# A change to a kernel

A Trainium2 kernel in raw Bass. Each change is traced through the code before it is run; then its result is given, and at the end why.

## The inputs

From the reference program:

~~~python
D_MODEL = 1024
BATCH = 1
SEQ = 128
DEPTH = 2
DEC_BATCH = 1
DEC_SEQ = 512
PAST_LEN = 128
GRID_W = 64
HEAD_DIM = 64
A_HEADS = 8
A_KV_HEADS = 2
B_HEADS = 8
NA_ROWS = 8
NA_COLS = 16
Q_BLOCK = 128
ROPE_THETA = 10000.0
D_INNER = 2 * D_MODEL
SSD_HEAD_DIM = 64
SSD_HEADS = D_INNER // SSD_HEAD_DIM
SSD_GROUPS = 4
SSD_STATE = 128
SSD_CONV = 5
SSD_CHUNK = 128
D_FF = 2816
N_MOD = 9
N_ATTN_LAYERS = (DEPTH + 1) // 2
N_SSD_LAYERS = DEPTH // 2
EPS = 1e-6
A_Q = A_HEADS * HEAD_DIM
A_KV = A_KV_HEADS * HEAD_DIM
B_W = B_HEADS * HEAD_DIM
ATTN_IN = A_Q + 2 * A_KV + 3 * B_W
ATTN_OUT = A_Q + B_W
SSD_BC = SSD_GROUPS * SSD_STATE
SSD_CONV_DIM = D_INNER + 2 * SSD_BC
SSD_IN = D_INNER + SSD_CONV_DIM + 2 * SSD_HEADS
kernel_name = "hybrid_flow_gqa_natten_ssd_macaron"
~~~

The reference program's inputs, by name, type and shape:

~~~text
x_prompt: float32 [1, 128, 1024]
x_sample: float32 [1, 512, 1024]
cache_attn_k: float32 [1, 1, 128, 2, 64]
cache_attn_v: float32 [1, 1, 128, 2, 64]
cache_na_k: float32 [1, 1, 128, 8, 64]
cache_na_v: float32 [1, 1, 128, 8, 64]
state_ssd_fwd: float32 [1, 1, 32, 64, 128]
state_ssd_bwd: float32 [1, 1, 32, 64, 128]
c: float32 [1, 1024]
c_ctx: float32 [1024]
w_mod: float32 [2, 1024, 9216]
b_mod: float32 [2, 9216]
norm_pre: float32 [2, 3, 1024]
norm_post: float32 [2, 3, 1024]
ffn_w_gate: float32 [2, 2, 1024, 2816]
ffn_w_up: float32 [2, 2, 1024, 2816]
ffn_w_down: float32 [2, 2, 2816, 1024]
attn_w_in: float32 [1, 1024, 2304]
attn_w_out: float32 [1, 1024, 1024]
attn_q_norm: float32 [1, 64]
attn_k_norm: float32 [1, 64]
na_rpb: float32 [1, 8, 15, 31]
ssd_w_in: float32 [1, 1024, 5184]
ssd_conv_w: float32 [1, 5, 3072]
ssd_conv_b: float32 [1, 3072]
ssd_dt_bias: float32 [1, 64]
ssd_a_log: float32 [1, 2, 32]
ssd_d: float32 [1, 32]
ssd_norm: float32 [1, 2048]
ssd_w_out: float32 [1, 2048, 1024]
~~~

## The kernel

This version passes the check below. Parts that the changes do not touch are left out, as marked.

~~~python
import concourse.bass as bass
from concourse import mybir
from contextlib import ExitStack
import numpy as np
F32 = mybir.dt.float32
F32R = mybir.dt.float32r
ACT = mybir.ActivationFunctionType
ALU = mybir.AluOpType
AXX = mybir.AxisListType.X
D = 1024
KD = D // 128
CTX, LAT = 128, 512
T = CTX + LAT
C = T // 2
# ... lines 15 to 22 left out
HD = 64
# ... lines 24 to 37 left out
class Unit:
    def __init__(self, p, n, hs, place):
        self.p, self.n, self.hs, self.place = p, n, hs, place
# ... lines 41 to 53 left out
def units_of(phases):
# ... lines 55 to 70 left out
    for i, u in enumerate(units):
# ... lines 72 to 76 left out
        u.before = [tenant[b] for b in u.banks if b in tenant]
# ... lines 78 to 94 left out
        self.eng, self.sem, self.n = eng, sem, 0
# ... lines 96 to 107 left out
        self.i, self.kind, self.t, self.b = i, kind, t, b
# ... lines 109 to 116 left out
def attention_jobs():
# ... lines 118 to 122 left out
    for job in jobs:
        job.g0 = n
        job.before = []
        for q in range(len(job.groups)):
            job.before.append(tenant.get(q))
# ... lines 128 to 131 left out
def build(nc, d, subs):
# ... lines 133 to 141 left out
    for u in units:
        if not u.place[0] and u.p.name in ("guA", "guB", "dnA") and u.u > FIRST:
# ... lines 144 to 148 left out
    with ctx:
        def sb(name, shape, dt=F32):
            return ctx.enter_context(nc.sbuf_tensor(name, shape, dt))
        def sem(name):
            return ctx.enter_context(nc.semaphore(name))
# ... lines 154 to 161 left out
        rb = sb("rb", [128, 2, C])
# ... lines 163 to 168 left out
        ones = sb("ones", [128, 128])
        eps = sb("eps", [128, 1])
        tick = sb("tick", [128, 3])
        mraw = sb("mraw", [128, 2, D])
# ... lines 173 to 182 left out
        sc = (at("sc0", [128, D], 2 * HB), at("sc1", [128, D], 89600))
# ... lines 184 to 194 left out
        sqb = at("sqb", [128, 2, T], 76288)
        rsb = at("rsb", [128, 2, T], 81408)
        ptr = (at("ptr", [128, 2 * T], 86528), nbuf[:, 0:2 * T])
        turned = at("turned", [128, LAT], 86528)
        tb = (mraw[:, :, :].rearrange("p a b -> p (a b)")[:, 0:6 * 256], at("tb", [128, 6 * 256], 35840))
        def at_m(name, shape, off, dt=F32):
            return nc.alloc_sbuf_tensor_at(name, shape, dt, offset=M0 + off)
        wfirst = at("wfirst", [128, 6, KD * 256], 0)
        first_rows = at("first_rows", [128, 2, 256], 49152)
        cond_cols = at("cond_cols", [128, KD * 32 + 2], 51200)
        pick = cond_cols[:, KD * 32:KD * 32 + 2]
        cond_rows = mraw[:, :, :].rearrange("p a b -> p (a b)")
        xs = at("xs", [128, XT + BCT, T], 0)
        zb = at("zb", [128, 4, T], 51200)
        pad = at("pad", [128, 2, T + 8], 61440)
        cv = at("cv", [128, 2, T + 4], 66624)
        yh = at("yh", [128, KD, T], 40960, F32R)
        yl = at("yl", [128, KD, T], 0, F32R)
        dtt = at("dtt", [128, BLK, 64], 83968)
        da = at("da", [128, BLK, 64], 85248)
        wdt = at("wdt", [128, 2, BLK, 32], 86528)
        cd = at("cd", [128, BLK, 64], 87808)
        dtr = at("dtr", [128, T], 89088)
        cw = at("cw", [128, 24, 6], 91648)
        svec = at("svec", [128, 2 * XT + 64 + 1], 92224)
        dvec, gvec, arow, dtb = svec[:, 0:XT], svec[:, XT:2 * XT], svec[:, 32:96], svec[:, 96:97]
        scst = at("scst", [128, 2 * 128 + 12], 82016)
        tmask, hmask, kmask = scst[:, 0:256].rearrange("p (w l) -> p w l", w=2), scst[:, 256:264], scst[:, 264:268]
        mflat = mraw[:, :, :].rearrange("p a b -> p (a b)")
        tri = mflat[:, 1280:1792].rearrange("p (k l) -> p k l", k=4)
        neg, ex, up = at("neg", [128, T], 71776), at("ex", [128, T], 74336), at("up", [128, T], 76896)
        sp_max, sp_ln = nbuf[:, T:2 * T], nbuf[:, 2 * T:3 * T]
        ec = at("ec", [128, 2, BLK, 32], 89088)
        lndt = at("lndt", [128, BLK, 64], 90368)
        cols_a = mflat[:, 0:1280].rearrange("p (j r) -> p j r", j=BLK)
        cols_d = nbuf[:, T:3 * T].rearrange("p (j r) -> p j r", j=BLK)
        hi_rows = nbuf[:, 0:T]
        lk = at("lk", [128, 2, T], 71776, F32R)
        rk_rows = at("rk_rows", [128, 2, T], 76896)
        third = (by_name["soutA", 4].u0 + 2) % SPLITS
        rk = (wh[:, third, 0:1024], wl[:, third, 0:1024])
        identr = wh[:, third, 1024:1152]
        tmaskr = wh[:, third, 1152:1408].rearrange("p (w l) -> p w l", w=2)
        em = mraw
        toff = at("toff", [128, 2, 1024], 61440)
        so = at("so", [128, 4, 512], 61440)
        btok = at("btok", [128, 512], 69632)
        sq4 = at("sq4", [128, 512], 93696)
        xtok = nbuf[:, 0:1024].rearrange("p (b c) -> p b c", b=2)
        ssq = nbuf[:, 1024:1024 + T]
        rflat = raw[:, :, :].rearrange("p a b -> p (a b)")
# ... lines 246 to 251 stand in the diff
        st = sb("st", [128, 4, 4, 2])
        P = ctx.enter_context(nc.psum_tensor("P", [128, 8, 512], F32))
        arrived = [sem("arrived0"), sem("arrived1")]
        marrived = [sem("marrived0"), sem("marrived1")]
        in_sem = sem("in_sem")
        x_in = [sem("x_in0"), sem("x_in1")]
        rows_in = sem("rows_in")
        cols_in = sem("cols_in")
        cond_spread = sem("cond_spread")
        cols_silu = sem("cols_silu")
        first_in = [sem("first_in%d" % k) for k in range(KD)]
        first_sum = sem("first_sum")
        first_cp = sem("first_cp")
        first_tr = sem("first_tr")
        first_mod = sem("first_mod")
        x_even = sem("x_even")
        x_odd = sem("x_odd")
        x_pair = sem("x_pair")
        hi_done = sem("hi_done")
        lo_done = sem("lo_done")
        unit_done = sem("unit_done")
        freed = {"dve": sem("freed_dve"), "act": sem("freed_act")}
        mod_mac = sem("mod_mac")
        consts = sem("consts")
        sc_in = sem("sc_in")
        silu_c = sem("silu_c")
        own = sem("own")
        sg_done = sem("sg_done")
        hh_done = sem("hh_done")
        h_ready = sem("h_ready")
        sq_done = [sem("sq_done0"), sem("sq_done1")]
        ssq_add = [sem("ssq_add0"), sem("ssq_add1")]
        sq_sum = [sem("sq_sum0"), sem("sq_sum1")]
# ... lines 285 to 290 stand in the diff
        xn_ready = [sem("xn_ready0"), sem("xn_ready1")]
        fac_ready = sem("fac_ready")
        fac_done = sem("fac_done")
        end_fac = sem("end_fac")
        log_in = sem("log_in")
        g_sq = sem("g_sq")
        g_add = sem("g_add")
        g_tot = sem("g_tot")
        g_eps = sem("g_eps")
        g_var = [sem("g_var0"), sem("g_var1")]
        attn_in = sem("attn_in")
        at_free = sem("at_free")
        tb_in = [sem("tb_in0"), sem("tb_in1")]
        kv_out = sem("kv_out")
        hq_sq = sem("hq_sq")
        hq_sum = sem("hq_sum")
        hq_log = sem("hq_log")
        hq_root = sem("hq_root")
        hq_norm = sem("hq_norm")
        rot_done = sem("rot_done")
        roped = sem("roped")
        va_tr = sem("va_tr")
        v_tr = sem("v_tr")
        v_cp = sem("v_cp")
        rc_done = sem("rc_done")
        qk_done = sem("qk_done")
        nm_done = sem("nm_done")
        p_done = sem("p_done")
        pn_done = sem("pn_done")
        tr_done = sem("tr_done")
        ptr_done = sem("ptr_done")
        pv_done = sem("pv_done")
        o_hi = sem("o_hi")
        o_done = sem("o_done")
        ssd_in = sem("ssd_in")
        st_in = sem("st_in")
        st_out = [sem("st_out%d" % i) for i in range(4)]
        z_scaled = sem("z_scaled")
        z_out = [sem("z_out%d" % i) for i in range(4)]
        z_back = [sem("z_back0"), sem("z_back1")]
        pad_done = sem("pad_done")
        conv_step = sem("conv_step")
        conv_done = sem("conv_done")
        xs_done = sem("xs_done")
        sp_dve = sem("sp_dve")
        sp_act = sem("sp_act")
        dt_tr = sem("dt_tr")
        dt_floor = sem("dt_floor")
        da_done = sem("da_done")
        ln_done = sem("ln_done")
        dec_sum = sem("dec_sum")
        dec_exp = sem("dec_exp")
# ... lines 343 to 379 left out
            return P[:, u.banks[0]:u.banks[0] + 2, 0:C] if len(u.hs) == 2 else P[:, u.banks[0], 0:C]
        def tokens(ap, u):
            return two(ap) if len(u.hs) == 2 else half(ap, u.hs[0])
        def half(ap, h):
            return ap[:, C * h:C * h + C]
        def bc_last(ap, n):
            return ap.rearrange("p (a o) -> p a o", o=1).to_broadcast([ap.shape[0], ap.shape[1], n])
        def bc_mid(ap, n):
            return ap.rearrange("p (o b) -> p o b", o=1).to_broadcast([ap.shape[0], n, ap.shape[1]])
        def chunk(j):
            return slice(128 * j, 128 * j + 128)
        def flat(s):
            return P[:, 2 * s:2 * s + 2, :].rearrange("p b c -> p (b c)")
        def score(job):
            if job.kind == "gl":
                return P[:, 0:4, :].rearrange("p (a b) c -> p a (b c)", a=2)[:, :, 0:T]
            b = 2 * (job.i % 2)
            return P[:, b:b + 2, 0:job.n]
        def maxima(job, h):
            return 2 * job.i + h + 1 if job.kind == "gl" else GLOBALS + job.i + 1
        def out_bank(job):
            return 7 if job.kind == "gl" else 6 + job.i % 2
        def y_bank(i):
            return 7 if ITEMS[i][0] == BLK - 1 and i % 2 else 6
        def grid(ap):
            return ap.rearrange("p (r c) -> p r c", c=64)
        def grid_columns(ap):
            return ap.rearrange("p (c r) -> p r c", r=8)
        def queries(ap, job):
            t0 = CTX + 128 * job.b if job.kind in ("gl", "nl") else 0
            return ap[:, t0:t0 + 128]
        PRE, POST = 0, 1
        def norm_no(kind, s):
            return 2 * s + kind
        def norm_bank(kind, s, h):
            return 4 + h if kind == PRE and s == 0 else 6 if kind == POST else 7
        def norm_total(kind, s, h):
            return P[:, norm_bank(kind, s, h), 0:C]
        def norm_before(kind, s, h):
            if h and not (kind == PRE and s == 0):
                return kind, s, 0
            if kind == POST:
                return (POST, s - 1, 1) if s else (PRE, 0, 1)
            return None if s == 0 else (PRE, s - 1, 1 if s > 1 else 0)
        ADDED = {PRE: (), POST: (1, 2, 3, 4, 5, 6)}
        DIRECT = {PRE: tuple(range(KD)), POST: (7,)}
        def added_before(kind, s):
            return 6 * s
        def direct_before(kind, s):
            return 7 * (s - 1) + (7 if kind else 0)
        def squares_before(kind, s):
            return KD * (norm_no(kind, s) - 1)
# ... lines 432 to 437 stand in the diff
        SQUARES = {0: {2: (0, 1, 2, 3), 3: (4, 5, 6, 7)}, 1: {2: (0, 1), 3: (2, 3), 4: (4, 5), 5: (6, 7)}}
# ... lines 439 to 446 stand in the diff
                for c in range(2):
                    sp.dma_start(sc[c][:, :], d["cond"][c]).then_inc(sc_in, 16)
            def load_mod(t):
                if t >= FIRST_MODS + 2:
                    sp.wait_ge(mod_mac, made(t - 1))
                sp.dma_start(mraw[:, t % 2, :], d["wmod"][t]).then_inc(marrived[t % 2], 16)
            def load_unit(u):
                if u.u >= 2:
                    sp.wait_ge(lo_done, u.u - 1)
                sp.dma_start(raw[:, u.u % 2, 0:u.p.nk * 128], d[u.p.w][u.p.w0 + u.n]).then_inc(arrived[u.u % 2], 16)
            def load_first(k):
                if k == 6:
                    sp.wait_ge(cond_spread, 4)
                if k == 7:
                    sp.wait_ge(first_sum, 1)
                dst = mraw[:, :, :].rearrange("p a b -> p (a b)") if k == 6 else wfirst[:, k % 7, :]
                sp.dma_start(dst, d["wfirst"][k]).then_inc(first_in[k], 16)
            def load_x(h):
                sp.dma_start(x[:, 4 * h:4 * h + 4, :], d["x"][:, 4 * h:4 * h + 4, :]).then_inc(x_in[h], 16)
            sp.dma_start(cond_cols[:, :], d["cond_cols"]).then_inc(cols_in, 16)
            sp.dma_start(cond_rows[0:1, :], d["cond_rows"]).then_inc(rows_in, 16)
            load_x(0)
            load_x(1)
            load_unit(units[0])
            load_unit(units[1])
            load_first(0)
            for dst, src in ((bmod[:, :, :], d["bmod"]), (npre[:, :, :, :], d["npre"]),
                             (npost[:, :, :, :], d["npost"]), (cst[:, :], d["cst"])):
                sp.dma_start(dst, src).then_inc(in_sem, 16)
            load_first(1)
            load_first(2)
            load_unit(units[2])
            for k in range(3, KD):
                load_first(k)
            def attention_inputs(p):
                sp.wait_ge(unit_done, p.u0)
                for dst, src in ((gqk[:, :], d["gqk"]), (kc[:, :, :], d["kc"]),
                                 (vc[:, :], d["vc"]), (trig[:, :, :], d["trig"])):
                    sp.dma_start(dst, src).then_inc(attn_in, 16)
            def ssd_inputs(p):
                sp.wait_ge(unit_done, p.u0)
                sp.wait_ge(mod_mac, made(2 * MT))
                for dst, src in ((tri[:, :, :], d["tri"]), (cw[:, :, :], d["cw"]), (svec[:, :], d["svec"]), (scst[:, :], d["scst"])):
                    sp.dma_start(dst, src).then_inc(ssd_in, 16)
            def ssd_states(p):
                sp.wait_ge(unit_done, p.u0)
                sp.dma_start(sbw[:, 3, :], d["s0"][1]).then_inc(st_in, 16)
                sp.dma_start(sf[:, :], d["s0"][0]).then_inc(st_in, 16)
                sp.wait_ge(lo_done, p.u0 + 2)
                for b in range(4):
                    sp.wait_ge(z_out[b], 16 * len(z_units[b::4]))
# ... lines 498 to 537 left out
        def _(pool):
            G = nc.gpsimd
            def add_square(kind, s, h, k):
                i = added_before(kind, s) + ADDED[kind].index(k)
                pool.wait_ge(sq_done[h], squares_before(kind, s) + k + 1)
                if k != ADDED[kind][0]:
                    pool.wait_ge(ssq_add[h], i)
                G.tensor_tensor(sq_slot(h, 0), sq_slot(h, 0), sq_slot(h, k), ALU.add).then_inc(ssq_add[h], 1)
# ... lines 546 to 580 left out
                pool.wait_ge(st_in, 32)
                pool.wait_ge(dec_exp, 2)
                for g in range(GROUPS):
                    faded(g)
                blocks(0, 0)
                blocks(0, 1)
                for i in range(-1, len(ITEMS)):
                    nxt = i + 1
                    if nxt < len(ITEMS):
                        both(nxt, 0)
                        if ITEMS[nxt][0]:
                            offs(nxt)
                        both(nxt, 1)
                    if i >= 1:
                        squares(i - 1)
                    if nxt < len(ITEMS):
                        j, g = ITEMS[nxt]
                        if g % 2 and j + 1 < BLK:
                            blocks(j + 1, g // 2)
                squares(len(ITEMS) - 1)
            def window(s, place, s_next):
                where, i = place
                if where == "L0" and 2 <= i:
                    add_square(POST, s, 0, i - 1)
                if where == "L1" and 2 <= i:
                    add_square(POST, s, 1, i - 1)
                if where == "L1" and s_next is not None:
                    for k in SQUARES[0].get(i, ()):
                        if k in ADDED[PRE]:
                            add_square(PRE, s_next, 0, k)
            for h in range(2):
                for k in ADDED[PRE]:
                    add_square(PRE, 0, h, k)
            for u in units:
                s = u.p.s
                if u.place[0] in ("L0", "L1"):
                    window(s, u.place, s + 1 if s < last_sub else None)
                if u.place[0] == "F0" and s:
                    for k in SQUARES[1].get(u.place[1], ()):
                        if k in ADDED[PRE]:
                            add_square(PRE, s, 1, k)
                if u.p.name == "sx" and u.u == u.p.u1 - 1:
                    scan()
        @block.scalar
        def _(act):
            def high(u):
                act.wait_ge(arrived[u.u % 2], 16 * (u.u // 2 + 1))
                if u.u >= SPLITS:
                    act.wait_ge(unit_done, u.u - SPLITS + 1)
                n = u.p.nk * 128
                nc.scalar.copy(wh[:, u.u % SPLITS, 0:n], raw[:, u.u % 2, 0:n]).then_inc(hi_done, 1)
            def square(kind, s, h, k):
# ... lines 633 to 638 stand in the diff
                elif k - 2 in ADDED[kind]:
                    act.wait_ge(ssq_add[h], added_before(kind, s) + ADDED[kind].index(k - 2) + 1)
                elif k - 2 in DIRECT[kind]:
                    act.wait_ge(sq_sum[h], direct_before(kind, s) + DIRECT[kind].index(k - 2) + 1)
                src = x if kind == PRE else ft
                nc.scalar.square(sq_slot(h, k), half(src[:, k, :], h)).then_inc(sq_done[h], 1)
            def first_root():
                act.wait_ge(consts, 1)
                nc.scalar.activation(tick[:, 0:1], eps[:, 0:1], ACT.Ln).then_inc(log_in, 1)
                for h in range(2):
                    act.wait_ge(tot_done[h], 1)
                    nc.scalar.activation(rb[:, h, :], norm_total(PRE, 0, h), ACT.Ln, bias=eps[:, 0:1], scale=1.0 / D).then_inc(lg_done[h], 1)
                first_copy(0)
                for h in range(2):
                    act.wait_ge(lg_done[h], 1)
                    nc.scalar.activation(rb[:, h, :], rb[:, h, :], ACT.Exp, scale=-0.5).then_inc(rb_ready[h], 1)
            def first_copy(k):
                act.wait_ge(first_sum, k + 1)
                if k >= 2:
                    act.wait_ge(first_tr, k - 1)
                nc.scalar.copy(first_rows[:, k % 2, :], P[:, 6 + k % 2, 0:256]).then_inc(first_cp, 1)
            def first_shifted(k):
                for h in range(2):
                    act.wait_ge(t_done[h], k + 1)
                for c, t0, t1 in WHOLE:
                    nc.scalar.activation(xh[:, k, t0:t1], ft[:, k, t0:t1], ACT.Identity, bias=mod[:, k, c:c + 1]).then_inc(xh_done[c], 1)
            def post_factor(s, k):
                act.wait_ge(fac_ready, 2 * s + 2)
                act.wait_ge(sq_done[0], squares_before(POST, s) + k + 1)
                for c, t0, t1 in SIDES[0]:
                    ins = nc.scalar.activation(ft[:, k, t0:t1], ft[:, k, t0:t1], ACT.Identity, scale=gp[:, k, c:c + 1])
                ins.then_inc(fac_done, 1)
            def end_factor(k):
                act.wait_ge(fac_ready, 2 * last_sub + 2)
# ... lines 673 to 678 stand in the diff
                    act.wait_ge(g_var[h], 1)
                    nc.scalar.activation(rb[:, h, :], rb[:, h, :], ACT.Ln).then_inc(lg_done[h], 1)
# ... lines 681 to 687 stand in the diff
                act.wait_ge(t_done[h], KD * s + k + 1)
                for c, t0, t1 in SIDES[h]:
                    ins = nc.scalar.activation(xh[:, k, t0:t1], ft[:, k, t0:t1], ACT.Identity, bias=mod[:, SHIFT[s] + k, c:c + 1])
                ins.then_inc(xh_done[h], 1)
            def post_square(s, h, u, k):
                act.wait_ge(freed["dve"], u.freed)
                square(POST, s, h, k)
            def window0(s, i, last):
                if i:
                    post_square(s, 1, units[by_name[last].u0 + KD + i - 1], i - 1)
                else:
                    post_square(s, 0, units[by_name[last].u0 + KD - 1], KD - 1)
                    post_factor(s, KD - 1)
                    root(POST, s, 0)
                if s < last_sub:
# ... lines 703 to 708 stand in the diff
                            shifted(s + 1, 0, k)
            def window1(s, i, last):
                if i == 0:
                    post_square(s - 1, 1, units[by_name[last].u1 - 1], KD - 1)
                    root(POST, s - 1, 1)
# ... lines 714 to 719 stand in the diff
                        shifted(s, 1, k)
            def head_square(k):
                act.wait_ge(freed["dve"], units[by_name["ain", 1].u0 + AHEAD + k].freed)
                if k >= 2:
                    act.wait_ge(hq_sum, k - 1)
                nc.scalar.square(sqb[:, k % 2, :], pt[:, k, :]).then_inc(hq_sq, 1)
            def head_root(k):
                r = rsb[:, k % 2, :]
                act.wait_ge(hq_sum, k + 1)
                if k >= 2:
                    act.wait_ge(hq_norm, k - 1)
                nc.scalar.activation(two(r), P[:, 6:8, 0:C], ACT.Ln, bias=eps[:, 0:1], scale=1.0 / HD).then_inc(hq_log, 1)
                act.wait_ge(hq_log, k + 1)
                nc.scalar.activation(r, r, ACT.Exp, scale=-0.5).then_inc(hq_root, 1)
            def prepare(i):
                if i == 0:
                    head_square(0)
                if i < 5:
                    head_root(i)
                    if i < 4:
                        head_square(i + 1)
            def load_bias(t):
                act.dma_start(tb[t % 2][:, :], d["bias"][t]).then_inc(tb_in[t % 2], 16)
            def exps(job):
                i, q = job.i, job.i % 4
                if i >= 2:
                    act.wait_ge(tr_done, jobs[i - 2].g1)
                for h in range(2):
                    act.wait_ge(nm_done, maxima(job, h))
                    nc.scalar.activation(pb[:, i % 2, h, 0:job.n], score(job)[:, h, :], ACT.Exp, bias=st[:, 1, q, h:h + 1],
                                         scale=1.0 if job.kind[0] == "n" else HD ** -0.5,
                                         accum_out=st[:, 2, q, h:h + 1]).then_inc(p_done, 1)
            def shares(job):
                i, q = job.i, job.i % 4
                act.wait_ge(rc_done, i - 15)
                for h in range(2):
                    p = pb[:, i % 2, h, 0:job.n]
                    nc.scalar.activation(p, p, ACT.Copy, scale=st[:, 3, q, h:h + 1]).then_inc(pn_done, 1)
            def turn(job):
                i = job.i
                if i >= 2:
                    act.wait_ge(pv_done, i - 1)
                for q, group in enumerate(job.groups):
                    act.wait_ge(tr_done, job.g0 + q + 1)
                    n = 128 * len(group)
                    nc.scalar.copy(ptr[i % 2][:, 512 * q:512 * q + n], P[:, 4 + q, 0:n]).then_inc(ptr_done, 1)
            def attention(p):
                act.wait_ge(hq_norm, 5)
                act.wait_ge(freed["dve"], units[p.u1 - 1].freed)
                act.dma_start(d["kv"][:, 0:2, :], pt[:, 4:6, 0:CTX]).then_inc(kv_out, 16)
                act.dma_start(d["kv"][:, 2:10, :], pt[:, 10:18, 0:CTX]).then_inc(kv_out, 16)
                load_bias(0)
                for f in range(4):
                    act.wait_ge(v_tr, f + 1)
                    nc.scalar.copy(vn[:, :, 128 * f:128 * f + 128], flat(f).rearrange("p (b c) -> p b c", b=8)).then_inc(v_cp, 1)
                act.wait_ge(v_tr, 5)
                nc.scalar.copy(vb[:, :], P[:, 4, :]).then_inc(v_cp, 1)
# ... lines 777 to 796 left out
            def decays(m):
                A = nc.scalar.activation
                if m == 0:
# ... lines 800 to 802 left out
                    A(sp_ln[0:64, :], up[0:64, :], ACT.Ln).then_inc(sp_act, 1)
                    act.wait_ge(ssd_in, 64)
                    A(arow, arow, ACT.Exp).then_inc(sp_act, 1)
                    nc.scalar.copy(identr, ident)
                    nc.scalar.copy(tmaskr, tmask)
                if m == 2:
                    act.wait_ge(dt_floor, 1)
                    A(lndt[:, :, :], lndt[:, :, :], ACT.Ln).then_inc(ln_done, 1)
# ... lines 811 to 817 left out
                if m in (5, 6):
# ... lines 819 to 821 left out
                    nc.scalar.copy(hi_rows.bitcast(F32R), flat(3)[:, 0:T]).then_inc(rows_hi, 1)
            def scan():
                A = nc.scalar.activation
                act.wait_ge(xs_done, XT + BCT + 2)
                for g in range(GROUPS):
# ... lines 827 to 829 left out
                    nc.scalar.copy(btok[:, 0:128 * len(LATE)], P[:, 5, 0:128 * len(LATE)]).then_inc(b_cp, 1)
                def tokens_of(j):
                    act.wait_ge(b_tr, GROUPS + j + 1)
                    act.wait_ge(s_sum, sum(1 for x in STATES[len(PREPASS):] if x[0] < j) + len(PREPASS))
                    nc.scalar.copy(btok[:, :], P[:, 7, :]).then_inc(b_cp, 1)
# ... lines 835 to 842 left out
                def square_y(i):
# ... lines 844 to 847 left out
                    nc.scalar.square(sq4[:, :].rearrange("p (q l) -> p q l", q=4), xs[:, 4 * g:4 * g + 4, chunk(j)]).then_inc(g_sq, 1)
                for i in range(-1, len(ITEMS)):
                    nxt = i + 1
                    if nxt < len(ITEMS):
# ... lines 852 to 855 left out
                        nc.scalar.copy(xtok[:, nxt % 2, :], P[:, 2, :]).then_inc(x_cp, 1)
# ... lines 857 to 865 left out
                def high_y(f):
                    act.wait_ge(y_done, GROUPS * (BLK - 1) + f // 4 + 1)
                    act.wait_ge(off_done, len(ITEMS) - GROUPS)
                    nc.scalar.copy((xh if f < KD else yh)[:, f % KD, :], xs[:, f, :]).then_inc(y_high, 1)
# ... lines 870 to 876 left out
            for c in range(2):
# ... lines 878 to 880 left out
                for k in (4 * c, 4 * c + 2):
                    act.wait_ge(x_in[c], 16)
                    nc.scalar.square(ft[:, k, :], x[:, k, :]).then_inc(x_even, 1)
# ... lines 884 to 894 left out
            for u in units:
# ... lines 896 to 898 left out
                where, i = u.place
# ... lines 900 to 920 left out
                elif p.name == "sx":
# ... lines 922 to 925 left out
                    nc.scalar.copy(pad[:, b, 2:2 + CTX], acc(u)[:, 0, 0:CTX])
                    nc.scalar.copy(pad[:, b, CTX + 6:C + 6], acc(u)[:, 0, CTX:C])
                    nc.scalar.copy(pad[:, b, C + 6:T + 6], acc(u)[:, 1, :]).then_inc(pad_done, 1)
# ... lines 929 to 932 left out
                elif p.name in ("sz", "szB"):
# ... lines 934 to 943 left out
                    nc.scalar.activation(z, z, ACT.Copy, scale=gvec[:, n:n + 1]).then_inc(z_scaled, 1)
# ... lines 945 to 953 left out
            act.wait_ge(lg_done[1], norm_no(POST, last_sub))
            act.wait_ge(log_in, 1)
            nc.scalar.activation(tick[:, 0:1], eps[:, 0:1], ACT.Ln)
# ... lines 957 to 960 left out
        def _(dve):
            V = nc.vector
            me = Steps(dve, own)
            V.memset(ones[:, :], 1.0)
            V.memset(eps[:, :], EPS).then_inc(consts, 1)
# ... lines 966 to 971 left out
            def gated_mean(h):
                dve.wait_ge(tot_done[h], norm_no(POST, 4) + 1)
                dve.wait_ge(g_eps, 1)
                V.scalar_tensor_tensor(rb[:, h, :], norm_total(POST, 4, h), 1.0 / D, ey[:, h, :], ALU.mult, ALU.add).then_inc(g_var[h], 1)
            def update(s, h, pair):
                dve.wait_ge(rb_ready[h], norm_no(POST, s) + 1)
                k = 2 * pair
                scale = rb[:, h, :]
                f2 = ft[:, k:k + 2, C * h:C * h + C]
                if h == 0 or s == last_sub:
# ... lines 982 to 985 left out
                    me(V.tensor_tensor(f2, f2, bc_mid(scale, 2), ALU.mult))
                else:
                    dve.wait_ge(fac_ready, 2 * s + 2)
                    for j in (k, k + 1):
                        me(V.scalar_tensor_tensor(half(ft[:, j, :], h), half(ft[:, j, :], h), gp[:, j, 1:2], scale,
# ... lines 991 to 994 left out
            def normed(s, h, k):
                dve.wait_ge(fac_ready, 2 * s + 1)
                dve.wait_ge(rb_ready[h], norm_no(PRE, s) + 1)
                for c, t0, t1 in SIDES[h]:
                    ins = V.scalar_tensor_tensor(ft[:, k, t0:t1], x[:, k, t0:t1], ga[:, k, c:c + 1],
                                                 rb[:, h, t0 - C * h:t1 - C * h], ALU.mult, ALU.mult)
# ... lines 1001 to 1007 left out
            def window0(s, i):
                if i == 0 and s == 4:
                    gated_mean(0)
                for pair in UPDATE[0].get(i, ()):
                    update(s, 0, pair)
                if s < last_sub:
                    for pair in NORMED[0].get(i, ()):
# ... lines 1015 to 1019 left out
            def window1(s, i):
# ... lines 1021 to 1025 left out
                for pair in UPDATE[1].get(i, ()):
                    update(s - 1, 1, pair)
                for pair in NORMED[1].get(i, ()):
# ... lines 1029 to 1033 left out
            def mod_tile(t):
# ... lines 1035 to 1037 left out
                w, products = mraw[:, t % 2, :], nbuf[:, 0:D]
# ... lines 1039 to 1065 left out
            def bias(job):
# ... lines 1067 to 1111 left out
            def attention(p):
                for i in range(len(jobs) + 2):
# ... lines 1114 to 1119 left out
                    if i + 1 < len(jobs) and jobs[i + 1].kind == "nl":
                        bias(jobs[i + 1])
# ... lines 1122 to 1314 left out
            def first_normed(k):
# ... lines 1316 to 1322 left out
                for c, t0, t1 in WHOLE:
                    V.scalar_tensor_tensor(ft[:, k, t0:t1], x[:, k, t0:t1], ga[:, k, c:c + 1],
                                           rb[:, :, :].rearrange("p h c -> p (h c)")[:, t0:t1], ALU.mult, ALU.mult).then_inc(t_done[c], 1)
# ... lines 1326 to 1356 left out
            for u in units:
                p, s, n = u.p, u.p.s, u.n
                where, i = u.place
# ... lines 1360 to 1410 left out
                elif p.name == "sx":
                    q = u.u - p.u0
                    b, w = q % 2, cw[:, n, :]
                    dve.wait_ge(pad_done, q + 1)
                    dve.wait_ge(xs_done, q + 1)
                    for k in range(5):
                        src = pad[:, b, k:k + T + 4]
                        if k == 0:
                            V.tensor_scalar(cv[:, b, :], src, w[:, 0:1], w[:, 5:6], ALU.mult, ALU.add).then_inc(freed["dve"], 2)
                            dve.wait_ge(freed["dve"], u.freed)
                        else:
                            ins = V.scalar_tensor_tensor(cv[:, b, :], src, w[:, k:k + 1], cv[:, b, :], ALU.mult, ALU.add)
                            if k < 4:
                                ins.then_inc(conv_step, 1)
                                dve.wait_ge(conv_step, 3 * q + k)
                    ins.then_inc(conv_done, 1)
                    if q == 0:
                        decays(6)
                    if u.u == p.u1 - 1:
                        scan()
                elif p.name == "szB":
                    decays(n)
                elif p.name == "sdt":
                    V.tensor_scalar(two(dtr[:, :]), acc(u), dtb, None, ALU.add).then_inc(freed["dve"], 2)
                if p.name == "soutA" and n == 2:
                    gated_floor()
                for t in mod_at.get(u.u, ()):
                    if s >= 2:
                        dve.wait_ge(silu_c, 6)
                    mod_tile(t)
                if p.name == "ain" and u.u == p.u1 - 1:
                    attention(p)
            for pair in range(KD // 2):
                update(last_sub, 1, pair)
        @block.tensor
        def _(pe):
            pe.wait_ge(consts, 1)
            def sq_total(kind, s, h, k, start, stop):
                return nc.tensor.matmul(norm_total(kind, s, h), ones[:, :], sq_slot(h, k), start=start, stop=stop)
            def total(kind, s, h, k):
                first = k == DIRECT[kind][0]
                before = norm_before(kind, s, h)
                if first and before:
                    pe.wait_ge(lg_done[before[2]], norm_no(before[0], before[1]) + 1)
                if first and (kind, s) == (POST, 4):
                    pe.wait_ge(g_eps, 1)
                if k == KD - 1 and ADDED[kind]:
                    pe.wait_ge(ssq_add[h], added_before(kind, s) + len(ADDED[kind]))
                    sq_total(kind, s, h, 0, first, False)
                pe.wait_ge(sq_done[h], squares_before(kind, s) + k + 1)
                if k == KD - 1:
# ... lines 1462 to 1478 stand in the diff
                        pe.wait_ge(lo_done, u.u + 1)
                    ins = products(u, k, xh, xl)
                    if k == KD - 1:
                        ins.then_inc(unit_done, 1)
                for k in range(KD):
                    for h in range(2):
                        pe.wait_ge(xn_ready[h], k + 1)
                    first_products(us[0], k)
                    if k + 2 < KD:
                        first_turn(k + 2)
                    first_products(us[1], k)
                    if k + 3 < KD:
                        first_sums(k + 3)
                    if k:
                        first_products(us[-1], k - 1)
                first_products(us[-1], KD - 1)
            def products(u, k, rh, rl):
                for w, m in ((wh, rh), (wh, rl), (wl, rh)):
                    for i, h in enumerate(u.hs):
                        ins = nc.tensor.matmul(P[:, u.banks[i], 0:C], w[:, u.u % SPLITS, k * 128:(k + 1) * 128],
                                               m[:, k, C * h:C * h + C],
                                               start=(k == 0 and w is wh and m is rh),
                                               stop=(k == u.p.nk - 1 and w is wl))
                return ins
            def unit(u):
                p, s = u.p, u.p.s
                rh, rl = {"dnA": (hh, hl), "dnB": (hh, hl), "soutB": (yh, yl)}.get(p.name, (xh, xl))
                for v in u.before:
                    pe.wait_ge(freed[v.p.freer], v.freed)
                pe.wait_ge(lo_done, u.u + 1)
                for k in range(p.nk):
                    if p.role == "F" and u.n == 0:
                        pe.wait_ge(xn_ready[u.hs[0]], KD * s + k + 1)
                    if p.name in ("dnA", "dnB") and u.n == 0:
                        for h in u.hs:
                            pe.wait_ge(h_ready, h_event[p.name[2], s, k, h] + 1)
                    if p.name == "aout" and u.n == 0:
                        pe.wait_ge(o_done, 1 + max(job.i for job in jobs if job.to == k))
                    if p.name == "soutA" and u.n == 0:
                        pe.wait_ge(y_split, k + 1)
                    if p.name == "soutB" and u.n == 0:
                        pe.wait_ge(y_split, KD + k + 1)
                    for tenth in range(10):
                        if min(p.nk - 1, tenth * p.nk // 10) == k:
                            if p.name == "ain" and not u.place[0]:
                                prepare(u.n - AHEAD, tenth, s)
                            if p.name == "szB":
                                decays((u.n, tenth), s)
                            if p.name == "sx" and u.u == p.u0:
                                decays((6, tenth), s)
                            if p.name == "soutA" and (u.n, tenth) == (2, 0):
                                gated_totals()
                            if u.place[0] == "L1":
                                window0(s, (u.place[1], tenth))
                            if u.place[0] == "F0" and s:
                                window1(s, (u.place[1], tenth))
# ... lines 1535 to 1559 left out
            def turn(job):
                i = job.i
                for q, group in enumerate(job.groups):
                    if job.before[q] is None:
                        pe.wait_ge(v_cp, 5)
                    else:
                        pe.wait_ge(ptr_done, job.before[q] + 1)
# ... lines 1567 to 1636 left out
            def decays(place, s):
                if place == (2, 0):
# ... lines 1639 to 1643 left out
                if place == (3, 0):
# ... lines 1645 to 1648 left out
                    mm(P[:, 7, 0:320], ones[:, :], da[:, :, :].rearrange("p j h -> p (j h)"), start=True, stop=True).then_inc(dec_sum, 1)
                if place == (4, 0):
# ... lines 1651 to 1655 left out
                if place in ((5, 0), (6, 5)):
                    t = place[0] - 5
# ... lines 1658 to 1786 left out
            def gated_totals():
                pe.wait_ge(g_add, len(ITEMS))
                for h in range(2):
                    ins = mm(P[:, 6 + h, 0:C], ones[:, :], ssq[:, C * h:C * h + C], start=True, stop=True)
# ... lines 1791 to 1807 left out
            for q in range(4):
                mm(P[:, q, :], ones[0:1, :], cond_rows[0:1, 512 * q:512 * q + 512], start=True, stop=True).then_inc(cond_spread, 1)
            for j in range(4):
                pe.wait_ge(x_pair, j + 1)
                for h in range(2):
                    ins = mm(norm_total(PRE, 0, h), ones[:, :], half(ft[:, 2 * j + 1, :], h), start=(j == 0), stop=(j == 3))
                    if j == 3:
                        ins.then_inc(tot_done[h], 1)
# ... lines 1816 to 1831 left out
            total(POST, last_sub, 1, KD - 1)
# ... lines 1833 to 1858 left out
def kernel(**inp):
# ... lines 1860 to 1879 left out
    put("cond_rows", np.stack([I["c_ctx"], I["c"][0]]).reshape(1, 2 * D))
    put("wfirst", I["w_mod"][0][:, 0:2 * D].reshape(KD, 128, 2, KD, 128).transpose(3, 1, 0, 2, 4).reshape(KD, 128, KD * 256))
# ... lines 1882 to 1886 left out
    put("wmod", I["w_mod"].transpose(0, 2, 1).reshape(2 * MT, 128, D))
    gu = [np.stack([units(I["ffn_w_gate"][l, f]), units(I["ffn_w_up"][l, f])], 1).reshape(2 * FFT, 128, D)
# ... lines 1889 to 1902 left out
    put("bias", neighbourhood_tables(I["na_rpb"][0]))
# ... lines 1904 to 1908 left out
    put("soutA", units(s_out[:D]))
    put("soutB", units(s_out[D:]))
# ... lines 1911 to 1920 left out
    kind = i // 8 % 4
# ... lines 1922 to 1929 left out
    y = r["y_d"].transpose(1, 0, 2).reshape(D, T).T
# ... lines 1931 to 1936 left out
~~~

## The check

Each version is built for the chip and then run in the instruction-level simulator with its race detector on. The run must end, and the outputs must be finite and agree with the reference within bounds. A version can fail by a data race, a semaphore race, a deadlock, NaN or inf, wrong values, a read of memory that it has not written, or a refusal by the build. The simulator fills memory that was never written with NaN and refuses most reads of bytes that still belong to an earlier tile.

## Change 1, to the kernel above

~~~diff
--- before.py
+++ after.py
@@ -246,6 +246,7 @@
         xw = rflat[:, 0:1024].rearrange("p (b c) -> p b c", b=2)
         zin = rflat[:, 1024:2048].rearrange("p (b f l) -> p b f l", b=2, f=4)
         eb = rflat[:, 2048:2560]
+        sq8 = at_m("sq8", [128, KD, T], 4 * KD * T)
         sf = at_m("sf", [128, 2048], 0)
         sbw = at_m("sbw", [128, 4, 2048], 8192)
         ey = at("ey", [128, 2, C], 83968)
@@ -285,6 +286,8 @@
         tot_done = [sem("tot_done0"), sem("tot_done1")]
         lg_done = [sem("lg_done0"), sem("lg_done1")]
         rb_ready = [sem("rb_ready0"), sem("rb_ready1")]
+        quad_sum = [sem("quad_sum0"), sem("quad_sum1")]
+        quad_cp = [sem("quad_cp0"), sem("quad_cp1")]
         x_ready = [sem("x_ready0"), sem("x_ready1")]
         t_done = [sem("t_done0"), sem("t_done1")]
         xh_done = [sem("xh_done0"), sem("xh_done1")]
@@ -432,6 +435,8 @@
         def sq_slot(h, k):
             i = 3 * h + (1 + k % 2 if k else 0)
             return nbuf[:, C * i:C * i + C]
+        def pre_slot(h, k):
+            return half(sq8[:, k, :], h)
         SIDES = (((0, 0, CTX), (1, CTX, C)), ((1, C, T),))
         SHIFT = {s: MT * (s // 3) + 3 * KD * (s % 3) for s in range(6)}
         UPDATE = {0: {1: (0, 1), 2: (2, 3)}, 1: {1: (0,), 2: (1,), 3: (2,), 4: (3,)}}
@@ -439,8 +444,8 @@
         NORMED = {0: {4: (0,), 5: (1,), 6: (2,), 7: (3,)}, 1: {6: (0,), 7: (1,), 8: (2,), 9: (3,)}}
         WHOLE = ((0, 0, CTX), (1, CTX, T))
         POST_TOTAL = {0: (0, 4), 1: (0, 5)}
-        PRE_DIRECT = {0: {(2, 9): (0, 1), (3, 1): (2,), (3, 3): (3,), (3, 5): (4,), (3, 7): (5,), (3, 9): (6, 7)},
-                      1: {(3, 4): (0, 1), (4, 4): (2, 3), (5, 4): (4, 5), (6, 0): (6, 7)}}
+        PRE_QUAD = {0: {(3, 1): 0, (3, 9): 1}, 1: {(4, 4): 0, (6, 0): 1}}
+        PRE_TOTAL = {0: (4, 3), 1: (6, 4)}
         @block.sync
         def _(sp):
             def load_conditions():
@@ -633,6 +638,8 @@
                 v = norm_no(kind, s)
                 if kind == PRE and s:
                     act.wait_ge(x_ready[h], KD * (s - 1) + k + 1)
+                    nc.scalar.square(pre_slot(h, k), half(x[:, k, :], h)).then_inc(sq_done[h], 1)
+                    return
                 if k == 0:
                     if v:
                         act.wait_ge(tot_done[h], v)
@@ -673,6 +680,9 @@
                 act.wait_ge(sq_done[1], squares_before(POST, last_sub) + k + 1)
                 f = half(ft[:, k, :], 1)
                 nc.scalar.activation(f, f, ACT.Identity, scale=gp[:, k, 1:2]).then_inc(end_fac, 1)
+            def quad_copy(s, h):
+                act.wait_ge(quad_sum[h], s)
+                nc.scalar.copy(sq_slot(h, 1), norm_total(PRE, s, h)).then_inc(quad_cp[h], 1)
             def root(kind, s, h):
                 n = norm_no(kind, s) + 1
                 if kind == POST and s == 4:
@@ -681,7 +691,8 @@
                 else:
                     act.wait_ge(tot_done[h], n)
                     act.wait_ge(consts, 1)
-                    nc.scalar.activation(rb[:, h, :], norm_total(kind, s, h), ACT.Ln, bias=eps[:, 0:1], scale=1.0 / D).then_inc(lg_done[h], 1)
+                    nc.scalar.activation(rb[:, h, :], norm_total(kind, s, h), ACT.Ln, bias=eps[:, 0:1],
+                                         scale=1.0 / (32 * D) if kind == PRE and s else 1.0 / D).then_inc(lg_done[h], 1)
                 act.wait_ge(lg_done[h], n)
                 nc.scalar.activation(rb[:, h, :], rb[:, h, :], ACT.Exp, scale=-0.5).then_inc(rb_ready[h], 1)
             def shifted(s, h, k):
@@ -703,6 +714,7 @@
                     for k in SQUARES[0].get(i, ()):
                         square(PRE, s + 1, 0, k)
                     if i == max(SQUARES[0]):
+                        quad_copy(s + 1, 0)
                         root(PRE, s + 1, 0)
                     for pair in NORMED[0].get(i, ()):
                         for k in (2 * pair, 2 * pair + 1):
@@ -714,6 +726,7 @@
                 for k in SQUARES[1].get(i, ()):
                     square(PRE, s, 1, k)
                 if i == max(SQUARES[1]):
+                    quad_copy(s, 1)
                     root(PRE, s, 1)
                 for pair in NORMED[1].get(i, ()):
                     for k in (2 * pair, 2 * pair + 1):
@@ -1462,17 +1475,34 @@
                     sq_total(kind, s, h, k, False, True).then_inc(tot_done[h], 1)
                 else:
                     sq_total(kind, s, h, k, first, False).then_inc(sq_sum[h], 1)
+            def quad(s, h, g):
+                before = norm_before(PRE, s, h)
+                if g == 0:
+                    pe.wait_ge(lg_done[before[2]], norm_no(before[0], before[1]) + 1)
+                pe.wait_ge(sq_done[h], squares_before(PRE, s) + 4 * g + 4)
+                for q in range(4):
+                    ins = nc.tensor.matmul(norm_total(PRE, s, h)[32 * q:32 * q + 32, :], ones[:, 0:32], pre_slot(h, 4 * g + q),
+                                           start=(g == 0), stop=(g == 1))
+                if g == 1:
+                    ins.then_inc(quad_sum[h], 1)
+            def quad_total(s, h):
+                pe.wait_ge(quad_cp[h], s)
+                nc.tensor.matmul(norm_total(PRE, s, h), ones[:, :], sq_slot(h, 1), start=True, stop=True).then_inc(tot_done[h], 1)
             def window0(s, place):
                 if place == POST_TOTAL[0]:
                     total(POST, s, 0, KD - 1)
                 if s < last_sub:
-                    for k in PRE_DIRECT[0].get(place, ()):
-                        total(PRE, s + 1, 0, k)
+                    if place in PRE_QUAD[0]:
+                        quad(s + 1, 0, PRE_QUAD[0][place])
+                    if place == PRE_TOTAL[0]:
+                        quad_total(s + 1, 0)
             def window1(s, place):
                 if place == POST_TOTAL[1]:
                     total(POST, s - 1, 1, KD - 1)
-                for k in PRE_DIRECT[1].get(place, ()):
-                    total(PRE, s, 1, k)
+                if place in PRE_QUAD[1]:
+                    quad(s, 1, PRE_QUAD[1][place])
+                if place == PRE_TOTAL[1]:
+                    quad_total(s, 1)
             def first_units(us):
                 def first_products(u, k):
                     if k == 0:
~~~

### Trace

1. The hunks in order.
 - Hunk 1: `sq8`, [128, 8, 640] fp32 at `M0 + 20480`, 20480 bytes per partition.
 - Hunk 2: four new semaphores, `quad_sum[h]` and `quad_cp[h]`.
 - Hunk 3: `pre_slot(h,k)`, the half `C*h` of row `k` of `sq8`.
 - Hunk 4: `PRE_DIRECT` becomes `PRE_QUAD` and `PRE_TOTAL`.
 - Hunk 5: `square` for PRE, s>=1, writes `sq8` and returns early.
 - Hunk 6: `quad_copy` copies PSUM bank 7 to `sq_slot(h,1)`.
 - Hunk 7: the scale in `root` becomes 1/(32 D) for PRE, s>=1.
 - Hunks 8 and 9: calls of `quad_copy` before `root`.
 - Hunk 10: PE gets `quad` and `quad_total`, and the window functions call them.

2. Values. `quad` with g=0 writes rows 32q..32q+31 of bank 7 with the column sums of row k=q. g=1 adds row k=4+q. After both, quadrant q holds the totals of rows q and q+4, repeated 32 times. `quad_total` multiplies by `ones` over all 128 partitions, so every output is 32 times the full sum. `scale=1.0 / (32 * D)` gives the mean, and `eps` is added after the scale, as before. `root(PRE, 0, h)` is not the path for s=0: `first_root` keeps 1/D, and its totals still come from whole-column sums. The condition `kind == PRE and s` receives s+1 in window0 and s>=1 in window1. Values agree.

3. Do the start flags destroy a partial sum? Four matmuls start in one bank, each with start=True at g=0. The Trainium skill's PSUM page says first_mm clears a bank within the quadrants written, so q=1 does not clear q=0. At g=1 start is False and the bits are set by g=0, so it adds. The output width 320 is the same both times. Nothing else printed starts in bank 7 between (3,1) and (3,9) or between (4,4) and (6,0): POST norms use bank 6, and the old code kept its PRE group open there over a wider span. Closed.

4. Operand legality. The stationary operand is `ones[:, 0:32]`, K=128, M=32; the moving one is [128, 320] fp32; the output starts at 0, 32, 64 or 96. The Trainium skill's TensorE page names these starts as column tiles, with one output of 32 partitions each. N=320 fits one bank. `norm_total` returns an access pattern of two dims, and slicing it again is used elsewhere (`flat(3)[:, 0:T]`). ScalarE reads PSUM and writes SBUF in `quad_copy`, which is legal.

5. Order around bank 7. `quad` g=0 waits `lg_done[before[2]]`. For s=1, h=0, `norm_before` gives (PRE,0,1), so lg_done[1] >= 1. For s=1, h=1 it gives (PRE,1,0), lg_done[0] >= 3. For s=5, h=0: (PRE,4,1), lg_done[1] >= 9. These are the waits `total` used. `quad_sum` rides on q=3 of g=1; matmuls complete in program order, so it covers the other seven. `quad_copy` waits `quad_sum[h] >= s`; per half there is one increment per s=1..5, so the counts match. `quad_total` overwrites the bank only after `quad_cp[h] >= s`, which follows the ScalarE read. `root` reads after `tot_done[h] >= 2s+1`: one PRE and one POST increment per sub-layer, as before.

6. Semaphore counts. PRE squares still raise `sq_done[h]` eight times. For s=1, `squares_before` = 8, so the waits are 12 and 16. For s=5: 72, waits 76 and 80. `sq_sum` is no longer raised. Does anyone still wait on it? The `DIRECT` branch in `square` is reached for POST only, where it needs k-2 = 7, i.e. k=9, which never happens; PRE returns before it. `total(PRE, ...)` has no printed caller left. Closed for printed lines.

7. `sq_slot(h,1)` is index 3h+2 of `nbuf`. Its POST users are k=1,3,5,7. Pool's adds end in `ssq_add`, which PE awaits in `total(POST, ..., KD-1)` at (0,4) or (0,5), ahead of the quads. `quad_sum` thus orders these reads before the copy. The next POST squares start with k=0, which waits `tot_done[h] >= 2s+1`, after `quad_total` has read the slot; k=1 follows on the same queue. The `mod_tile` scratch `nbuf[:, 0:D]` sits on units with a false `place[0]`, outside the windows.

8. Who else owns the bytes of `sq8`? `sf` (8192) and `sbw` (32768) fill M0 up to 40960, the size of two [128,8,640] tensors, and `sq8` is the second. `high_y` waits `off_done` before it writes `xh`, which fits M0 holding `xh` followed by `xl`. The declaration is left out. Suppose it is `xl`. Half 0 of `sq8` is written in L1 at i=2,3. L1 units read columns of half 1 only (`C * h`), and `x_ready[0]` follows the POST total of half 0, hence all L0 units. Half 1 is written in F0 at i=2..5, when F0 units read half 0; `x_ready[1]` follows the POST total of half 1, after all L1 units.

9. Later rewriting of those bytes: a new `xl` half needs `normed`, which waits `rb_ready[h]`, which follows `quad_total`, which follows both quads on PE. The new rows come only after the reads. If the second block were `ft`, the same chain would hold, because `update` of row k precedes `x_ready`. State tensors are dead before `soutA` reads its operands, which the passing code must already arrange for this region. SBUF does not grow, provided M0's block is as `sbw` shows.

10. New blocking. ScalarE at L1 i=3 now waits for `tot_done` raised at (4,3) instead of (3,9), so PE must enter unit 4. Can PE do so? It needs `lo_done` of unit 4, hence `high` of it already issued. The ScalarE loop lines are left out. In F0, though, the old code had ScalarE at i=5 wait for (6,0), which PE reaches only after `lo_done` of unit 6; splits therefore run at least one unit ahead there. The bank release for an L unit is DVE's (`post_square` waits `freed["dve"]`). DVE's first `normed` of half 0 is at i=4, needing (4,3), matching the old F0 relation of i=6 with (6,0). F0 now waits for (6,4), k=3 of unit 6, with only `quad_cp` between, which ScalarE raises before waiting on the total.

11. Earlier waits on PE: (3,1) now needs squares 0..3, made by ScalarE at i=2 from updates at DVE i=1; (4,4) needs squares made at i=2,3. Neither depends on a later PE place. (3,9) and (6,0) need all eight, as the old code did. No cycle appears.

12. Weighing. No certain fault was found. The riskiest new access is the write of `pre_slot` into the M0 block; `act.wait_ge(x_ready[h], KD * (s - 1) + k + 1)` with the half split closes it. The residual risks are the hidden owner of that block and the one-unit lookahead at (4,3). The forecast is a pass.

Verdict before the run: it passes the check (chance of passing: 82 in 100).

### Result

The version passed the check. It also gave the right result on a Trainium2 chip.

## Why change 1 passed

A near version deadlocked:

~~~text
DeadlockException: Deadlock detected!
simulate(): machine quiescent with 42 timeline(s) still parked — deadlock:
  core 0 I-1335: parked on SemWait { wait: SyncWait { sync_type: semaphore, id: 140, ant_name: Some("sq_done1"), wait_mode: sem_ge_imm, wait_value: Some(4), wait_reg: None }, receive_overhead_ns: 8 }
  core 0 I-14764: parked on SemWait { wait: SyncWait { sync_type: semaphore, id: 139, ant_name: Some("sq_done0"), wait_mode: sem_ge_imm, wait_value: Some(20), wait_reg: None }, receive_overhead_ns: 29 }
  core 0 I-2206: parked on SemWait { wait: SyncWait { sync_type: semaphore, id: 151, ant_name: Some("quad_sum0"), wait_mode: sem
~~~

From that version to this one:

~~~diff
--- before.py
+++ after.py
@@ -1480,5 +1480,5 @@
                 if g == 0:
                     pe.wait_ge(lg_done[before[2]], norm_no(before[0], before[1]) + 1)
-                pe.wait_ge(sq_done[h], KD * norm_no(PRE, s) + 4 * g + 4)
+                pe.wait_ge(sq_done[h], squares_before(PRE, s) + 4 * g + 4)
                 for q in range(4):
                     ins = nc.tensor.matmul(norm_total(PRE, s, h)[32 * q:32 * q + 32, :], ones[:, 0:32], pre_slot(h, 4 * g + q),
~~~

The easiest break is the count in `quad`. `sq_done[h]` rises only for squares made by `square`; `first_root`'s totals come from `x_even`/`x_pair` work, so PRE of sub-layer 0 adds nothing to it. Before PRE of sub-layer 1 only POST 0 has added 8, which `squares_before`, `KD * (norm_no(kind, s) - 1)`, gives. The early-returning branch of `square` keeps `.then_inc(sq_done[h], 1)`. The waits are then 12 and 16, and `quad` needs nothing later than the PRE squares.

The near version waited for `KD * norm_no(PRE, s) + 4 * g + 4`, 20 for s=1, g=0. That is the parked wait on `sq_done0`. At most 16 can arrive before `quad_copy(s + 1, 0)`, where ScalarE waits for `quad_sum0`, raised only after that quad. ScalarE is thus stuck at L1 i=3, with three half-1 POST squares made. The wait `sq_done1` for 4 is likely Pool's `add_square` with k=3. The rule, that a wait must not exceed the increments issued ahead of the raising queue's own block on the waiter's result, comes from the code; the message confirms it.

The quadrant starts are safe by the Trainium skill's PSUM page: a zero region is the bank times the quadrants written. The 32-fold repetition is cancelled by `1.0 / (32 * D)`.

The trace in hindsight. The forecast was right. Step 6 decided it: `squares_before` is 8 at s=1 and 72 at s=5, so the waits are 12, 16 and 76, 80, and these recount correctly. It did not say why the first norm is left out of the count.

Step 5 is false where it says "(PRE,0,1), so lg_done[1] >= 1": for s=1, h=0 `1 if s > 1 else 0` gives (PRE, 0, 0), so the wait is `lg_done[0]` >= 1.

Step 8 rested on a guessed owner of the M0 block, step 7 partly on unseen placements, and step 10 on the left-out ScalarE loop. The pass settles these for the simulator, and the right result on the chip agrees.

To carry over. When a new wait counts on a semaphore shared by successive norms, recount which earlier norms really raise it, and check that the target is reached before the raising queue blocks on the waiter's own result.
